# Spatial-gating MLP and bidirectional gated linear attention block with output projection

A Trainium2 kernel in Tile, and a series of changes to it. Each change is traced through the code, then its result is given.

The kernel normalises five blocks of 512 tokens, splits activations and weights into fp16 high and low parts, and projects them on TensorE into PSUM. ScalarE, VectorE and GPSIMD build the gates, the spatial-gating branch and the forward attention state; partial results go to DRAM scratch, and `g_out` reloads them as `L` tiles in reverse order, finishes the backward state in `U`, and fills one of two halves of `OT` for `g_main`. Work is written as Python generators: each `slot` call steps `mains`, `early` and `aux`, starts the new main unit with `next(main)`, and only then issues the matmuls collected in `late`. Tiles share a few buffers per tag, such as one for `"th"`, two for `"ok"`, `"tr"` and `"hT"`, and six for `"W"`. Tile adds the semaphores, so correctness rests on the order in which the generators place writes, reads and tile reuse.

## The inputs

The reference program's inputs, by name, type and shape:

~~~text
x_prompt: float32 [1, 512, 1024]
x_sample: float32 [1, 2048, 1024]
norm_pre: float32 [1, 1024]
w_in: float32 [1, 1024, 3104]
w_sp: float32 [1, 4, 128, 128]
b_sp: float32 [1, 4, 128]
g_v_a: float32 [1, 512]
w_gk_fwd: float32 [1, 16, 256]
b_gk_fwd: float32 [1, 256]
w_gk_bwd: float32 [1, 16, 256]
b_gk_bwd: float32 [1, 256]
g_norm_b: float32 [1, 128]
w_out: float32 [1, 1024, 1024]
norm_post: float32 [1, 1024]
~~~

## The kernel

This version passes the check below.

~~~python
from contextlib import ExitStack
import concourse.bass as bass
import concourse.tile as tile
from concourse import bass_isa, mybir
from concourse._compat import with_exitstack
from concourse.masks import make_identity
F32 = mybir.dt.float32
F32R = mybir.dt.float32r
F16 = mybir.dt.float16
I32 = mybir.dt.int32
AF = mybir.ActivationFunctionType
ALU = mybir.AluOpType
AX = mybir.AxisListType
P = 128
D = 1024
KC = 8
BT = 512
NB = 5
H = 4
DK = 64
EPS = 1e-6
GN = 16.0
COL_U, COL_V, COL_Z, COL_Q, COL_VB, COL_ZB, COL_LR = 0, 512, 1024, 1536, 2048, 2560, 3072
XS = 1024.0
WS = 16384.0
VS = 512.0
@with_exitstack
def tile_hybrid_gmlp_gla(ctx: ExitStack, tc: tile.TileContext, x_prompt, x_sample, norm_pre, w_in,
                         w_sp, b_sp, g_v_a, w_gk_fwd, b_gk_fwd, w_gk_bwd, b_gk_bwd, g_norm_b,
                         w_out, norm_post, y_prompt, y_sample):
    nc = tc.nc
    PSUM = bass.MemoryType.PSUM
    cp = ctx.enter_context(tc.tile_pool(name="const", bufs=1))
    wp = ctx.enter_context(tc.tile_pool(name="wpool", bufs=6))
    hp = ctx.enter_context(tc.tile_pool(name="hpool", bufs=2))
    bp = ctx.enter_context(tc.tile_pool(name="big", bufs=3))
    xp = ctx.enter_context(tc.tile_pool(name="xpool", bufs=2))
    tp = ctx.enter_context(tc.tile_pool(name="temps", bufs=1))
    sp = ctx.enter_context(tc.tile_pool(name="small", bufs=3))
    dp = ctx.enter_context(tc.tile_pool(name="scratch", bufs=1, space=bass.MemoryType.DRAM))
    pj = ctx.enter_context(tc.tile_pool(name="ps_proj", bufs=2, space=PSUM))
    pt = ctx.enter_context(tc.tile_pool(name="ps_tr", bufs=2, space=PSUM))
    psx = ctx.enter_context(tc.tile_pool(name="ps_sc", bufs=1, space=PSUM))
    po = ctx.enter_context(tc.tile_pool(name="ps_out", bufs=2, space=PSUM))
    def xrows(t, n):
        if t < 512:
            return x_prompt[0, t:t + n, :]
        return x_sample[0, t - 512:t - 512 + n, :]
    def yrows(t, n):
        if t < 512:
            return y_prompt[0, t:t + n, :]
        return y_sample[0, t - 512:t - 512 + n, :]
    scr = [dp.tile([P, 4, 5, BT], F32, name=f"scr{b}", tag=f"scr{b}") for b in range(NB)]
    ident = cp.tile([P, P], F32, name="ident")
    make_identity(nc, ident)
    neghalf = cp.tile([P, 4], F32, name="neghalf")
    nc.vector.memset(neghalf, -0.5)
    npre = cp.tile([P, KC], F32, name="npre")
    nc.sync.dma_start(out=npre, in_=norm_pre[0].rearrange("(k p) -> p k", p=P))
    anp = cp.tile([P, KC], F32, name="anp")
    nc.scalar.activation(anp, npre, AF.Abs)
    ones1 = cp.tile([1, P], F32, name="ones1")
    nc.vector.memset(ones1, 1.0)
    early, mains, aux, late = [], [], [], []
    def step(tasks, rev=False):
        for g in list(reversed(tasks) if rev else tasks):
            if next(g, "end") == "end":
                tasks.remove(g)
    def slot(main=None, new=(), first=(), rev=False, bg=0):
        early.extend(first)
        aux.extend(new)
        step(mains)
        step(early)
        step(aux, rev)
        work(bg)
        if main is not None:
            mains.append(main)
            next(main)
        for f in late:
            f()
        late.clear()
    hT = [None] * NB
    def x_square(xt, junk, name):
        ms = sp.tile([P, 1], F32, name=f"xms{name}", tag="xms", bufs=4)
        nc.scalar.activation(junk, xt, AF.Square, accum_out=ms)
        return ms
    def x_scale(ms):
        nc.vector.tensor_scalar(ms, ms, 1.0 / (D * XS * XS), EPS / (XS * XS), op0=ALU.mult, op1=ALU.add)
        nc.gpsimd.tensor_tensor(ms, ms, neghalf[:, 0:1], op=ALU.pow)
        return ms
    def x_split(b, i, xs, xt, ms):
        nc.scalar.activation(xs[:, 0, :], xt, AF.Copy, scale=ms)
        nc.vector.scalar_tensor_tensor(xs[:, 1, :], xt, ms, xs[:, 0, :], op0=ALU.mult, op1=ALU.subtract)
    def x_transpose(b, i, xs):
        for a in range(2):
            nc.sync.dma_start_transpose(out=hT[b][:, :, a, i * P:(i + 1) * P], in_=xs[:, a, :])
    def g_xprep(b, i, brief=False):
        xt = xp.tile([P, D], F32, name=f"x{b}_{i}", tag="x")
        nc.sync.dma_start(out=xt, in_=xrows(b * BT + i * P, P))
        yield
        xs = xp.tile([P, 2, D], F16, name=f"xs{b}_{i}", tag="x")
        ms = x_scale(x_square(xt, xs[:, 0, :], f"{b}_{i}"))
        if not brief:
            yield
        x_split(b, i, xs, xt, ms)
        yield
        if i == 0:
            hT[b] = hp.tile([P, KC, 2, BT], F16, name=f"hT{b}", tag="hT")
        x_transpose(b, i, xs)
    def x0_transpose(i, xt):
        trs = []
        for j in range(2):
            tr = pt.tile([P, 4, P], F32, name=f"xtr{i}_{j}", tag="tr")
            for k in range(4):
                nc.tensor.transpose(tr[:, k, :], xt[:, (4 * j + k) * P:(4 * j + k + 1) * P], ident)
            trs.append(tr)
        return trs
    def x0_hi(i, trs):
        for j in range(2):
            nc.scalar.activation(hT[0][:, 4 * j:4 * j + 4, 0, i * P:(i + 1) * P], trs[j], AF.Copy)
    def x0_lo(i, trs, j):
        nc.vector.tensor_tensor(hT[0][:, 4 * j:4 * j + 4, 1, i * P:(i + 1) * P], trs[j],
                                hT[0][:, 4 * j:4 * j + 4, 0, i * P:(i + 1) * P], op=ALU.subtract)
    def pow2_below(m2, name):
        nc.vector.tensor_scalar(m2, m2, 1e-30, None, op0=ALU.max)
        e = sp.tile([m2.shape[0], 1], F32, name=f"e_{name}", tag=f"s_e{m2.shape[0]}", bufs=2)
        nc.vector.tensor_scalar(e.bitcast(I32), m2.bitcast(I32), 0x7F800000, None, op0=ALU.bitwise_and)
        return e
    def row_bound(mx, name):
        nc.vector.tensor_tensor(mx, mx, anp, op=ALU.mult)
        m1 = sp.tile([P, 1], F32, name=f"m1_{name}", tag="s_m1", bufs=2)
        nc.vector.tensor_reduce(m1, mx, axis=AX.X, op=ALU.max)
        return m1
    def all_max(m1, name):
        m2 = sp.tile([P, 1], F32, name=f"m2_{name}", tag="s_m2", bufs=2)
        nc.gpsimd.partition_all_reduce(m2, m1, channels=P, reduce_op=bass_isa.ReduceOp.max)
        return m2
    def scales(e, name):
        inv = sp.tile([P, 1], F32, name=f"inv_{name}", tag="s_inv", bufs=2)
        nc.vector.reciprocal(inv, e)
        nps = sp.tile([P, KC], F32, name=f"nps_{name}", tag="s_nps", bufs=3)
        nc.vector.tensor_scalar(nps, npre, inv, WS, op0=ALU.mult, op1=ALU.mult)
        ev = cp.tile([P, 1], F32, name=f"ev_{name}")
        nc.vector.tensor_scalar(ev, e, 1.0 / (XS * WS), None, op0=ALU.mult)
        return nps, ev
    w_rows = w_in[0].rearrange("(k p) c -> p k c", p=P)
    def split_k(hi, lo, r, s):
        nc.scalar.activation(hi, r, AF.Copy, scale=s)
        nc.vector.scalar_tensor_tensor(lo, r, s, hi, op0=ALU.mult, op1=ALU.subtract)
    raws, rawt, W, EV, EVH = {}, {}, {}, {}, {}
    def wload(col, name, where, halves=(0, 1)):
        if 0 in halves:
            pool, tag = (wp, "W") if where == "W" else (hp, "hT")
            r = pool.tile([P, KC, 512], F32, name=f"raw_{name}", tag=tag)
            raws[name] = [r[:, k, :] for k in range(KC)]
            rawt[name] = r
        for j in halves:
            nc.sync.dma_start(out=rawt[name][:, 4 * j:4 * j + 4, :], in_=w_rows[:, 4 * j:4 * j + 4, col:col + 512])
    def g_wprep(name):
        mx = sp.tile([P, KC], F32, name=f"mx_{name}", tag="s_mx", bufs=2)
        pool, tag = (pt, "tr") if name == "zb" else (po, "ok")
        junk = pool.tile([P, 512], F32, name=f"absj_{name}", tag=tag)
        for k in range(0, KC, 2):
            nc.scalar.activation(junk, raws[name][k], AF.Abs, accum_out=mx[:, k:k + 1])
            if name == "zb" and k in (0, 4):
                nc.scalar.activation(junk, raws[name][k + 1], AF.Abs, accum_out=mx[:, k + 1:k + 2])
            else:
                nc.vector.tensor_reduce(mx[:, k + 1:k + 2], raws[name][k + 1], axis=AX.X, op=ALU.max,
                                        apply_absolute_value=True)
            yield
        m2 = all_max(row_bound(mx, name), name)
        yield
        nps, EV[name] = scales(pow2_below(m2, name), name)
        EVH[name] = cp.tile([P, 1], F32, name=f"evh_{name}")
        nc.gpsimd.tensor_scalar(EVH[name], EV[name], DK ** -0.5 if name == "qk" else 0.5, None, op0=ALU.mult)
        w = wp.tile([P, KC, 2, 512], F16, name=f"w_{name}", tag="W")
        W[name] = w
        pool_k = () if name == "zb" else (2, 5)
        for k in pool_k:
            nc.gpsimd.tensor_tensor(raws[name][k], raws[name][k], nps[:, k:k + 1].to_broadcast([P, 512]), op=ALU.mult)
        if pool_k:
            yield
        for n, k in enumerate([k for k in range(KC) if k not in pool_k]):
            split_k(w[:, k, 0, :], w[:, k, 1, :], raws[name][k], nps[:, k:k + 1])
            yield
            if pool_k and n % 3 == 2:
                k = pool_k[n // 3]
                nc.scalar.activation(w[:, k, 0, :], raws[name][k], AF.Copy)
                nc.gpsimd.tensor_tensor(w[:, k, 1, :], raws[name][k], w[:, k, 0, :], op=ALU.subtract)
                yield
    background = []
    def work(n):
        for _ in range(n):
            while background and next(background[0], "end") == "end":
                background.pop(0)
    def load_lr():
        raws["lr"] = tp.tile([P, KC, 32], F32, name="raw_lr", tag="ga")
        nc.sync.dma_start(out=raws["lr"], in_=w_rows[:, :, COL_LR:COL_LR + 32])
    def g_wprep_lr():
        r = raws["lr"]
        mx = sp.tile([P, KC], F32, name="mx_lr", tag="s_mx", bufs=2)
        nc.vector.tensor_reduce(mx, r, axis=AX.X, op=ALU.max, apply_absolute_value=True)
        m2 = all_max(row_bound(mx, "lr"), "lr")
        yield
        nps, EV["lr"] = scales(pow2_below(m2, "lr"), "lr")
        w = cp.tile([P, KC, 64], F16, name="w_lr")
        W["lr"] = w
        nc.vector.tensor_tensor(r, r, nps.rearrange("p (k o) -> p k o", o=1).to_broadcast([P, KC, 32]), op=ALU.mult)
        nc.scalar.activation(w[:, :, 0:32], r, AF.Copy)
        nc.vector.tensor_tensor(w[:, :, 32:64], r, w[:, :, 0:32], op=ALU.subtract)
    C = {}
    def load_consts():
        C["wsp_raw"] = tp.tile([P, H, P], F32, name="wsp_raw", tag="pr")
        nc.sync.dma_start(out=C["wsp_raw"], in_=w_sp[0].rearrange("h i j -> i h j"))
        C["gk_raw"] = tp.tile([16, 2, H, DK], F32, name="gk_raw", tag="kt")
        nc.sync.dma_start(out=C["gk_raw"][:, 0], in_=w_gk_fwd[0].rearrange("r (h d) -> r h d", d=DK))
        nc.sync.dma_start(out=C["gk_raw"][:, 1], in_=w_gk_bwd[0].rearrange("r (h d) -> r h d", d=DK))
        bgk = C["bgk"] = cp.tile([P, H], F32, name="bgk")
        nc.sync.dma_start(out=bgk[0:64], in_=b_gk_fwd[0].rearrange("(h p) -> p h", p=DK))
        nc.sync.dma_start(out=bgk[64:128], in_=b_gk_bwd[0].rearrange("(h p) -> p h", p=DK))
        bsp = C["bsp"] = cp.tile([P, H, P], F32, name="bsp")
        nc.sync.dma_start(out=bsp, in_=b_sp[0].partition_broadcast(P))
        gv = C["gv"] = cp.tile([P, H], F32, name="gv")
        nc.sync.dma_start(out=gv, in_=g_v_a[0].rearrange("(h p) -> p h", p=P))
        gnorm = C["gnorm"] = cp.tile([P, 1], F32, name="gnorm")
        nc.sync.dma_start(out=gnorm, in_=g_norm_b[0].rearrange("(p o) -> p o", o=1))
    def g_consts():
        jlec = cp.tile([P, P], F32, name="jlec")
        nc.gpsimd.memset(jlec, 1.0)
        nc.gpsimd.affine_select(out=jlec, in_=jlec, compare_op=ALU.is_ge, fill=0.0, base=0,
                                pattern=[[1, P]], channel_multiplier=-1)
        C["jmask"] = jlec.bitcast(I32).rearrange("p (o c) -> p o c", o=1).to_broadcast([P, H, P])
        C["smask"] = smask = cp.tile([P, 2 * BT], F16, name="smask")
        nc.gpsimd.memset(smask, 1.0)
        nc.gpsimd.memset(smask.rearrange("p (c t) -> p c t", t=P)[:, :, 0:1], 0.0)
        gk_hi = tp.tile([16, 2, H, DK], F32R, name="gk_hi", tag="ob")
        nc.scalar.activation(gk_hi, C["gk_raw"], AF.Copy)
        gk_lo = tp.tile([16, 2, H, DK], F32R, name="gk_lo", tag="S")
        nc.gpsimd.tensor_tensor(gk_lo, C["gk_raw"], gk_hi.bitcast(F32), op=ALU.subtract)
        wgs = tp.tile([P, H, 2, DK], F32, name="wgs", tag="t3")
        nc.gpsimd.memset(wgs, 0.0)
        yield
        for d in range(2):
            for j, part in enumerate((gk_hi, gk_lo, gk_hi)):
                r0 = 64 * d + 16 * j
                nc.sync.dma_start(out=wgs[r0:r0 + 16, :, d, :], in_=part[:, d].bitcast(F32))
        yield
        wg = C["wg"] = cp.tile([P, H, 2, DK], F32R, name="wg")
        nc.vector.tensor_copy(wg, wgs)
    def g_consts_sp():
        m_sp = sp.tile([P, 1], F32, name="m_sp", tag="s_m1", bufs=2)
        nc.vector.tensor_reduce(m_sp, C["wsp_raw"], axis=AX.XY, op=ALU.max, apply_absolute_value=True)
        m2 = all_max(m_sp, "sp")
        yield
        e_sp = pow2_below(m2, "sp")
        s_sp = sp.tile([P, 1], F32, name="s_sp", tag="s_inv", bufs=2)
        nc.vector.reciprocal(s_sp, e_sp)
        nc.vector.tensor_scalar(s_sp, s_sp, WS, None, op0=ALU.mult)
        nc.vector.tensor_scalar(C["gv"], C["gv"], e_sp, 1.0 / (WS * VS), op0=ALU.mult, op1=ALU.mult)
        wtr = pt.tile([P, H, P], F32, name="wtr", tag="tr")
        def mm():
            for h in range(H):
                nc.tensor.transpose(wtr[:, h, :], C["wsp_raw"][:, h, :], ident)
        late.append(mm)
        yield
        wspT = C["wspT"] = cp.tile([P, H, 2, P], F16, name="wspT")
        split_k(wspT[:, :, 0, :], wspT[:, :, 1, :], wtr, s_sp)
    ab = cp.tile([P, 2, 4 * NB, H], F32, name="ab")
    wst = cp.tile([P, 4 * NB, H], F32, name="wst")
    U = cp.tile([P, H, P], F32, name="U")
    def proj_tok(b, i, w, name):
        ps = pj.tile([P, 512], F32, name=name, tag="pj")
        n = 0
        for k in range(KC):
            for a, c in ((0, 0), (0, 1), (1, 0)):
                nc.tensor.matmul(ps, lhsT=hT[b][:, k, a, i * P:(i + 1) * P], rhs=w[:, k, c, :],
                                 start=(n == 0), stop=(n == 3 * KC - 1))
                n += 1
        return ps
    def proj_ch(b, w, col, name):
        ps = pj.tile([P, 512], F32, name=name, tag="pj")
        n = 0
        for k in range(KC):
            for a, c in ((0, 0), (1, 0), (0, 1)):
                nc.tensor.matmul(ps, lhsT=w[:, k, c, col:col + P], rhs=hT[b][:, k, a, :],
                                 start=(n == 0), stop=(n == 3 * KC - 1))
                n += 1
        return ps
    va = [None] * NB
    vb = [None] * NB
    QE = [None] * NB
    KE = [None] * NB
    lrs = [None] * NB
    ev_v = [None, None]
    def v_stats(b, i, ps, tag):
        v = tp.tile([P, 512], F32, name=f"vf{b}_{i}", tag=tag)
        for j in range(2):
            hs = slice(256 * j, 256 * (j + 1))
            nc.scalar.activation(v[:, hs], ps[:, hs], AF.Gelu_apprx_tanh, scale=ev_v[j])
        st = sp.tile([P, 6], F32, name=f"vst{b}_{i}", tag="vst")
        nc.vector.bn_stats(st, v)
        mv = sp.tile([P, 2], F32, name=f"vmv{b}_{i}", tag="vmv", bufs=4)
        nc.vector.bn_aggr(mv, st)
        rs = sp.tile([P, 1], F32, name=f"vrs{b}_{i}", tag="vrs", bufs=4)
        nc.vector.tensor_scalar(rs, mv[:, 1:2], 1.0 / (VS * VS), EPS / (VS * VS), op0=ALU.mult, op1=ALU.add)
        nc.gpsimd.tensor_tensor(rs, rs, neghalf[:, 0:1], op=ALU.pow)
        return v, mv, rs
    def v_split(b, i, v, mv, rs):
        if i == 0:
            va[b] = tp.tile([P, 4, 2, 512], F16, name=f"va{b}", tag="va")
        nc.vector.tensor_scalar(v, v, mv[:, 0:1], rs, op0=ALU.subtract, op1=ALU.mult)
        hi, lo = va[b][:, i, 0, :], va[b][:, i, 1, :]
        nc.scalar.activation(hi, v, AF.Copy)
        nc.gpsimd.tensor_tensor(lo, v, hi, op=ALU.subtract)
    def g_v(b, i):
        ps = proj_tok(b, i, W["v"], f"pv{b}_{i}")
        yield
        v = v_stats(b, i, ps, ("gu", "th")[i % 2])
        yield
        v_split(b, i, *v)
    gus = {}
    def g_u(b, h):
        pu = proj_ch(b, W["u"], h * P, f"pu{b}_{h}")
        yield
        gus[b, h] = tp.tile([P, BT], F32, name=f"gu{b}_{h}", tag=("gu", "gm", "ga", "gs")[h] if b == 0 else "gu")
        nc.scalar.activation(gus[b, h], pu, AF.Gelu_apprx_tanh, scale=EV["u"])
    def g_z(b, h):
        pz = proj_ch(b, W["z"], h * P, f"pz{b}_{h}")
        yield
        th = tp.tile([P, 4, P], F32, name=f"th{b}_{h}", tag="th")
        t = th.rearrange("p c t -> p (c t)")
        nc.scalar.activation(t, pz, AF.Tanh, scale=EVH["z"])
        nc.vector.scalar_tensor_tensor(t, t, 1.0, pz, op0=ALU.add, op1=ALU.mult)
        nc.gpsimd.tensor_tensor(t, t, gus[b, h], op=ALU.mult)
        sv = pt.tile([P, 4, P], F32, name=f"sv{b}_{h}", tag="tr")
        def mm():
            for i in range(4):
                for n, (a, c) in enumerate(((0, 0), (0, 1), (1, 0))):
                    nc.tensor.matmul(sv[:, i, :], lhsT=va[b][:, i, a, h * P:(h + 1) * P], rhs=C["wspT"][:, h, c, :],
                                     start=(n == 0), stop=(n == 2))
        late.append(mm)
        yield
        t3 = tp.tile([P, 4, P], F32, name=f"t3{b}_{h}", tag="t3")
        nc.vector.scalar_tensor_tensor(t3, sv, C["gv"][:, h:h + 1],
                                       C["bsp"][:, h:h + 1, :].to_broadcast([P, 4, P]), op0=ALU.mult, op1=ALU.add)
        nc.vector.scalar_tensor_tensor(t3, th, EVH["z"], t3, op0=ALU.mult, op1=ALU.mult)
        yield
        nc.sync.dma_start(out=scr[b][:, :, 4, h * P:(h + 1) * P], in_=t3)
    def g_zb(b, i):
        ps = proj_tok(b, i, W["zb"], f"pzb{b}_{i}")
        yield
        th = tp.tile([P, BT], F32, name=f"tb{b}_{i}", tag=("t3", "kt")[i % 2])
        nc.scalar.activation(th, ps, AF.Tanh, scale=EVH["zb"])
        nc.vector.scalar_tensor_tensor(th, th, 1.0, ps, op0=ALU.add, op1=ALU.mult)
        yield
        nc.sync.dma_start(out=scr[b][:, i, 2, :], in_=th)
    def g_vb(b, i):
        ps = proj_tok(b, i, W["vb"], f"pvb{b}_{i}")
        yield
        if i == 0:
            vb[b] = bp.tile([P, 4, 512], F32, name=f"vb{b}", tag="big8")
        nc.scalar.activation(vb[b][:, i, :], ps, AF.Copy, scale=EV["vb"])
    def g_qk(b, c):
        ps = proj_ch(b, W["qk"], c * P, f"pqk{b}_{c}")
        yield
        dst = QE[b] if c < 2 else KE[b]
        s = EVH["qk"] if c < 2 else EV["qk"]
        for hh in range(2):
            h = 2 * (c % 2) + hh
            for d in range(2):
                o = dst[64 * d:64 * d + 64, h, :]
                nc.vector.scalar_tensor_tensor(o, ps[64 * hh:64 * hh + 64, :], s[64 * d:64 * d + 64], o,
                                               op0=ALU.mult, op1=ALU.mult)
        yield
        if c == 1:
            for i in range(4):
                nc.sync.dma_start(out=scr[b][:, i, 1, :].rearrange("p (h t) -> p h t", t=P),
                                  in_=QE[b][:, :, i * P:(i + 1) * P])
    def g_lr(b):
        plr = pt.tile([P, 4, 64], F32, name=f"plr{b}", tag="tr")
        def mm():
            for i in range(4):
                for k in range(KC):
                    for a in range(2):
                        n = 64 if a == 0 else 32
                        nc.tensor.matmul(plr[:, i, 0:n], lhsT=hT[b][:, k, a, i * P:(i + 1) * P],
                                         rhs=W["lr"][:, k, 0:n], start=(k == 0 and a == 0),
                                         stop=(k == KC - 1 and a == 1))
        late.append(mm)
        yield
        t = tp.tile([P, 4, 2, 2, 16], F32, name=f"lrt{b}", tag="gm")
        nc.scalar.activation(t.rearrange("p i a d r -> p i (a d r)"), plr, AF.Copy, scale=EV["lr"])
        l = tp.tile([P, 4, 2, 16], F32, name=f"lrl{b}", tag="ga")
        nc.vector.tensor_tensor(l, t[:, :, 0], t[:, :, 1], op=ALU.add)
        sk = tp.tile([P, 4, 2, 4, 16], F32, name=f"lrk{b}", tag="gs")
        nc.gpsimd.memset(sk[:, :, :, 3, :], 0.0)
        nc.vector.tensor_copy(sk[:, :, :, 0, :].bitcast(F32R), l)
        nc.gpsimd.tensor_copy(sk[:, :, :, 1, :], sk[:, :, :, 0, :])
        nc.vector.tensor_tensor(sk[:, :, :, 2, :].bitcast(F32R), l, sk[:, :, :, 0, :], op=ALU.subtract)
        tr = pt.tile([P, 4, P], F32, name=f"lrtr{b}", tag="tr")
        def tr_mm():
            for i in range(4):
                nc.tensor.transpose(tr[:, i, :], sk[:, i].rearrange("p d g r -> p (d g r)"), ident)
        late.append(tr_mm)
        yield
        o = tp.tile([P, 4, P], F32R, name=f"lr{b}", tag="lrs")
        nc.scalar.activation(o[0:64], tr[0:64], AF.Copy)
        nc.vector.tensor_copy(o[64:128, :, ::-1], tr[64:128])
        lrs[b] = o
    def g_gates(b):
        A = QE[b] = bp.tile([P, H, BT], F32, name=f"QE{b}", tag="big8")
        M = KE[b] = bp.tile([P, H, BT], F32, name=f"KE{b}", tag="big8")
        def gate(h):
            ps = pt.tile([P, 512], F32, name=f"pg{b}_{h}", tag="tr")
            def mm():
                nc.tensor.matmul(ps, lhsT=C["wg"][:, h].rearrange("p g d -> p (g d)"),
                                 rhs=lrs[b].rearrange("p c t -> p (c t)"), start=True, stop=True)
            late.append(mm)
            return ps
        def evac(h, ps):
            bias = C["bgk"][:, h:h + 1]
            nc.scalar.activation(A[:, h, :], ps, AF.Abs, bias=bias)
            nc.vector.tensor_scalar(M[:, h, :], ps, bias, 0.0, op0=ALU.add, op1=ALU.min)
        pg = [gate(0), gate(1)]
        yield
        evac(0, pg[0])
        evac(1, pg[1])
        pg = [gate(2), gate(3)]
        yield
        evac(2, pg[0])
        evac(3, pg[1])
        nc.scalar.activation(A, A, AF.Exp, scale=-1.0)
        yield
        nc.scalar.activation(A, A, AF.Ln, bias=1.0)
        yield
        Av = A.rearrange("p h (c t) -> p h c t", t=P)
        Mv = M.rearrange("p h (c t) -> p h c t", t=P)
        for h in (0, 2):
            nc.vector.tensor_tensor(M[:, h:h + 2], A[:, h:h + 2], M[:, h:h + 2], op=ALU.subtract)
            nc.vector.tensor_tensor_scan(A[:, h:h + 2].rearrange("p h t -> p (h t)"), C["smask"],
                                         M[:, h:h + 2].rearrange("p h t -> p (h t)"), 0.0, op0=ALU.mult, op1=ALU.add)
            if h == 0:
                yield
        mid = Av[:, :, :, 63:64]
        for h in (0, 2):
            nc.gpsimd.tensor_tensor(Mv[64:128, h:h + 2], Av[64:128, h:h + 2, :, ::-1],
                                    mid[64:128, h:h + 2].to_broadcast([64, 2, 4, P]), op=ALU.subtract)
        nc.vector.tensor_tensor(Mv[0:64], Av[0:64], mid[0:64].to_broadcast([64, H, 4, P]), op=ALU.subtract)
        abv = ab[:, :, 4 * b:4 * b + 4, :].rearrange("p a c (h o) -> p a h c o", o=1)
        nc.vector.tensor_copy(abv[:, 0], mid)
        nc.vector.tensor_tensor(abv[:, 1], Av[:, :, :, 127:128], mid, op=ALU.subtract)
        yield
        nc.scalar.activation(A, M, AF.Exp, scale=-1.0 / GN)
        nc.scalar.activation(M, M, AF.Exp, scale=1.0 / GN)
        abb = ab[:, :, 4 * b:4 * b + 4, :]
        nc.scalar.activation(abb, abb, AF.Exp, scale=-1.0 / GN)
        g0 = 4 * b + (1 if b < 2 else 0)
        g1 = 4 * b + 4
        nc.vector.tensor_tensor(wst[0:64, g0:g1, :], ab[0:64, 0, g0:g1, :], ab[0:64, 1, g0 - 1:g1 - 1, :],
                                op=ALU.mult)
        if b == 0:
            nc.vector.tensor_tensor(wst[64:128, 0:3, :], ab[64:128, 0, 0:3, :], ab[64:128, 1, 1:4, :], op=ALU.mult)
        if b == NB - 1:
            nc.vector.tensor_tensor(wst[64:128, 4:19, :], ab[64:128, 0, 4:19, :], ab[64:128, 1, 5:20, :],
                                    op=ALU.mult)
    def decay_row(rows, g):
        n = rows.stop - rows.start
        return wst[rows, g, :].rearrange("p (h o) -> p h o", o=1).to_broadcast([n, H, P])
    PE_TR = (3, 18, 19)
    def g_gla(b, i):
        g = 4 * b + i
        first = g in (0, 4)
        f, r = slice(0, 64), slice(64, 128)
        tk = slice(i * P, (i + 1) * P)
        X = psx.tile([P, H, P], F32, name=f"X{g}", tag="X")
        Y = psx.tile([P, H, P], F32, name=f"Y{g}", tag="Y")
        kt = tp.tile([P, H, P], F32, name=f"kt{g}", tag="kt")
        on_pe = g in PE_TR
        tr = pt.tile([P, H, P], F32, name=f"ktr{g}", tag="tr") if on_pe else None
        def k_transpose(q):
            d = slice(32 * q, 32 * q + 32)
            for c in range(4):
                nc.vector.transpose(out=kt[32 * c:32 * c + 32, :, d],
                                    in_=KE[b][d, :, i * P + 32 * c:i * P + 32 * c + 32])
        def mm():
            for h in range(H):
                nc.tensor.matmul(X[:, h, :], lhsT=KE[b][f, h, tk], rhs=QE[b][f, h, tk], start=True, stop=True)
                nc.tensor.matmul(Y[:, h, :], lhsT=KE[b][r, h, tk], rhs=QE[b][r, h, tk], start=True, stop=True)
            if on_pe:
                for h in range(H):
                    nc.tensor.transpose(tr[:, h, :], KE[b][:, h, tk], ident)
        late.append(mm)
        if not on_pe:
            k_transpose(0)
            k_transpose(1)
        yield
        pr = tp.tile([P, H, P], F32, name=f"pr{g}", tag="pr")
        nc.scalar.activation(pr, Y, AF.Copy)
        nc.vector.copy_predicated(pr, C["jmask"], X)
        if on_pe:
            nc.scalar.activation(kt, tr, AF.Copy)
        else:
            k_transpose(2)
            k_transpose(3)
        yield
        S = tp.tile([P, H, P], F32, name=f"S{g}", tag="S")
        if first:
            nc.gpsimd.memset(S[f], 0.0)
        else:
            nc.gpsimd.tensor_tensor(S[f], U[f], decay_row(f, g), op=ALU.mult)
        kv = po.tile([P, H, P], F32, name=f"kv{g}", tag="ok")
        o = po.tile([P, H, P], F32, name=f"o{g}", tag="ok")
        def kv_mm():
            for h in range(H):
                nc.tensor.matmul(kv[:, h, :], lhsT=kt[:, h, :], rhs=vb[b][:, i, h * P:(h + 1) * P],
                                 start=True, stop=True)
            for h in range(H):
                nc.tensor.matmul(o[:, h, :], lhsT=pr[:, h, :], rhs=vb[b][:, i, h * P:(h + 1) * P],
                                 start=True, stop=True)
        late.append(kv_mm)
        yield
        if first:
            nc.vector.tensor_copy(U[f], kv[f])
        else:
            nc.vector.tensor_tensor(U[f], kv[f], S[f], op=ALU.add)
        nc.scalar.activation(S[r], kv[r], AF.Copy)
        ob = tp.tile([P, H, P], F32, name=f"ob{g}", tag="ob")
        nc.scalar.activation(ob, o, AF.Copy)
        yield
        nc.sync.dma_start(out=scr[b][:, i, 3, :], in_=S)
        nc.sync.dma_start(out=scr[b][:, i, 0, :], in_=ob)
    wo = {}
    npost = []
    R3 = {}
    def g_wout(n, half, j):
        r = xp.tile([P, 2, 512], F32, name=f"wor{n}_{half}_{j}", tag="x")
        k0 = 4 * half + 2 * j
        nc.sync.dma_start(out=r, in_=w_out[0].rearrange("(k p) c -> p k c", p=P)[:, k0:k0 + 2, n * 512:(n + 1) * 512])
        yield
        if j == 0:
            wo[n, half] = wp.tile([P, 4, 2, 512], F32R, name=f"wo{n}_{half}", tag="W")
        w = wo[n, half]
        hi, lo = w[:, 2 * j:2 * j + 2, 0, :], w[:, 2 * j:2 * j + 2, 1, :]
        if half == 0:
            nc.scalar.activation(hi, r, AF.Copy)
            nc.vector.tensor_tensor(lo, r, hi.bitcast(F32), op=ALU.subtract)
        else:
            nc.scalar.activation(hi, r, AF.Copy, scale=C["gnorm"])
            nc.vector.scalar_tensor_tensor(lo, r, C["gnorm"], hi.bitcast(F32), op0=ALU.mult, op1=ALU.subtract)
    def g_npost():
        for n in range(2):
            t = tp.tile([P, 512], F32, name=f"npost{n}", tag=("lrs", "gs")[n])
            nc.sync.dma_start(out=t, in_=norm_post[0, n * 512:(n + 1) * 512].partition_broadcast(P))
            npost.append(t)
        yield
    order = [3, 2, 1, 0] + list(range(4 * NB - 1, 3, -1))
    NT = len(order)
    def g_out(t, brief=False):
        g = order[t]
        b, i = g // 4, g % 4
        last = g in (3, 4 * NB - 1)
        if t % 3 == 1:
            L = wp.tile([P, 5, 512], F32, name=f"L{g}", tag="W")
        else:
            L = hp.tile([P, 5, 512], F32, name=f"L{g}", tag="hT")
        nc.sync.dma_start(out=L, in_=scr[b][:, i])
        yield
        if not brief:
            yield
        r = slice(64, 128)
        kvb = L[r, 3, :].rearrange("p (h e) -> p h e", e=P)
        if last:
            nc.vector.tensor_copy(U[r], kvb)
            nc.vector.memset(kvb, 0.0)
        else:
            tmp = tp.tile([P, H, P], F32, name=f"ub{g}", tag="ga")
            nc.vector.tensor_tensor(tmp[r], U[r], decay_row(r, g), op=ALU.mult)
            if g not in (0, 4):
                nc.vector.tensor_tensor(U[r], tmp[r], kvb, op=ALU.add)
            nc.scalar.activation(kvb, tmp[r], AF.Copy)
        ps = po.tile([P, H, P], F32, name=f"oi{g}", tag="ok")
        def mm():
            for h in range(H):
                nc.tensor.matmul(ps[:, h, :], lhsT=L[:, 1, h * P:(h + 1) * P], rhs=L[:, 3, h * P:(h + 1) * P],
                                 start=True, stop=True)
        late.append(mm)
        yield
        o = L[:, 0, :].rearrange("p (h e) -> p h e", e=P)
        nc.vector.tensor_tensor(o, o, ps, op=ALU.add)
        sq = tp.tile([P, H, P], F32, name=f"sq{g}", tag="gm")
        ms = sp.tile([P, H], F32, name=f"oms{g}", tag="oms")
        for h in range(H):
            nc.scalar.activation(sq[:, h, :], o[:, h, :], AF.Square, accum_out=ms[:, h:h + 1])
        if not brief:
            yield
        nc.vector.tensor_scalar(ms, ms, 1.0 / P, EPS, op0=ALU.mult, op1=ALU.add)
        nc.gpsimd.tensor_tensor(ms, ms, neghalf, op=ALU.pow)
        OT = R3["OT"][:, t % 2]
        oa = L[:, 4, :].rearrange("p (k t) -> p k t", t=P)
        nc.scalar.activation(OT[:, 0:4, 0, :], oa, AF.Copy)
        nc.vector.tensor_tensor(OT[:, 0:4, 1, :], oa, OT[:, 0:4, 0, :].bitcast(F32), op=ALU.subtract)
        nc.vector.tensor_scalar(ms, ms, EVH["zb"], None, op0=ALU.mult)
        for h in range(H):
            nc.vector.scalar_tensor_tensor(o[:, h, :], o[:, h, :], ms[:, h:h + 1], L[:, 2, h * P:(h + 1) * P],
                                           op0=ALU.mult, op1=ALU.mult)
        ot = tp.tile([P, H, P], F32, name=f"ot{g}", tag="ot")
        for q in range(4):
            for c in range(4):
                nc.vector.transpose(out=ot[32 * c:32 * c + 32, :, 32 * q:32 * q + 32],
                                    in_=o[32 * q:32 * q + 32, :, 32 * c:32 * c + 32])
        yield
        nc.scalar.activation(OT[:, 4:8, 0, :], ot, AF.Copy)
        nc.gpsimd.tensor_tensor(OT[:, 4:8, 1, :], ot, OT[:, 4:8, 0, :].bitcast(F32), op=ALU.subtract)
    ys = {}
    def g_main(t, n):
        g = order[t]
        OT = R3["OT"][:, t % 2]
        ps = pj.tile([P, 512], F32, name=f"py{g}_{n}", tag="pj")
        parts = 2 if (t, n) == (NT - 1, 1) else 1
        cols = [slice(j * 512 // parts, (j + 1) * 512 // parts) for j in range(parts)]
        pss = [ps, psx.tile([P, 512], F32, name="py_end", tag="X") if parts > 1 else None]
        for cs, bank in zip(cols, pss):
            m = 0
            for k in range(KC):
                w = wo[n, k // 4]
                for a, c in ((0, 0), (0, 1), (1, 0)):
                    nc.tensor.matmul(bank[:, cs], lhsT=OT[:, k, a, :], rhs=w[:, k % 4, c, cs],
                                     start=(m == 0), stop=(m == 3 * KC - 1))
                    m += 1
        if n == 0:
            if t == 0:
                R3["xres"] = tp.tile([P, 2, D], F32, name="xres", tag="va")
            nc.sync.dma_start(out=R3["xres"][:, t % 2, :], in_=xrows(g * P, P))
        yield
        if n == 0:
            ys[g] = (xp.tile([P, D], F32, name=f"y{g}", tag="x"), sp.tile([P, 3], F32, name=f"yms{g}", tag="yms"))
        y, ms = ys[g]
        junk = tp.tile([P, 512], F16, name=f"junk{g}_{n}", tag="gu")
        for j, cs in enumerate(cols):
            nc.scalar.activation(junk[:, cs], pss[j][:, cs], AF.Square, accum_out=ms[:, n + j:n + j + 1])
            nc.vector.tensor_tensor(y[:, n * 512:(n + 1) * 512][:, cs], pss[j][:, cs], npost[n][:, cs], op=ALU.mult)
            if j:
                nc.vector.tensor_tensor(ms[:, 0:1], ms[:, 0:1], ms[:, 1:2], op=ALU.add)
        if n == 0:
            return
        r = sp.tile([P, 1], F32, name=f"yr{g}", tag="yr")
        nc.vector.tensor_tensor(r, ms[:, 0:1], ms[:, parts:parts + 1], op=ALU.add)
        nc.vector.tensor_scalar(r, r, 1.0 / D, EPS, op0=ALU.mult, op1=ALU.add)
        nc.gpsimd.tensor_tensor(r, r, neghalf[:, 0:1], op=ALU.pow)
        if t < NT - 1:
            yield
        for n in range(2):
            cs = slice(n * 512, (n + 1) * 512)
            nc.vector.scalar_tensor_tensor(y[:, cs], y[:, cs], r, R3["xres"][:, t % 2, cs], op0=ALU.mult, op1=ALU.add)
            if t == NT - 1:
                nc.sync.dma_start(out=yrows(g * P, P)[:, cs], in_=y[:, cs])
        if t < NT - 1:
            yield
            nc.sync.dma_start(out=yrows(g * P, P), in_=y)
    ctx.enter_context(tc.manual_schedule())
    hT[0] = hp.tile([P, KC, 2, BT], F16, name="hT0", tag="hT")
    W["v"] = wp.tile([P, KC, 2, 512], F16, name="w_v", tag="W")
    x01 = []
    rawv = []
    def load_v(j):
        r = bp.tile([P, KC, 256], F32, name=f"raw_v{j}", tag="big8")
        for k in (0, 4):
            nc.sync.dma_start(out=r[:, k:k + 4, :], in_=w_rows[:, k:k + 4, COL_V + 256 * j:COL_V + 256 * (j + 1)])
        rawv.append(r)
    def load_x(i):
        xt = xp.tile([P, D], F32, name=f"x0_{i}", tag="x")
        nc.sync.dma_start(out=xt, in_=xrows(i * P, P))
        x01.append(xt)
    load_x(0)
    load_v(0)
    load_x(1)
    x23 = bp.tile([P, 2, D], F32, name="x23", tag="big8")
    nc.sync.dma_start(out=x23, in_=x_prompt[0, 2 * P:4 * P, :].rearrange("(i p) c -> p i c", p=P))
    xs0 = [x01[0], x01[1], x23[:, 0, :], x23[:, 1, :]]
    load_v(1)
    load_lr()
    wload(COL_ZB, "zb", "W", (0,))
    def sq0(i):
        return x_square(xs0[i].rearrange("p (k c) -> p k c", c=P), hT[0][:, :, 0, i * P:(i + 1) * P], f"0_{i}")
    def maxv(j, k, mx):
        nc.vector.tensor_reduce(mx[:, k:k + 4], rawv[j][:, k:k + 4, :], axis=AX.X, op=ALU.max,
                                apply_absolute_value=True)
    pv = [po.tile([P, 512], F32, name="pv0_0", tag="ok"), po.tile([P, 512], F32, name="pv0_1", tag="ok"),
          psx.tile([P, 512], F32, name="pv0_2", tag="X"), psx.tile([P, 512], F32, name="pv0_3", tag="Y")]
    def v0_mm(i, j, k):
        cs = slice(256 * j, 256 * (j + 1))
        for n, (a, c) in enumerate(((0, 0), (0, 1), (1, 0))):
            nc.tensor.matmul(pv[i][:, cs], lhsT=hT[0][:, k, a, i * P:(i + 1) * P], rhs=W["v"][:, k, c, cs],
                             start=(k == 0 and n == 0), stop=(k == KC - 1 and n == 2))
    def v0_split(j, k, nps):
        cs = slice(256 * j, 256 * (j + 1))
        split_k(W["v"][:, k, 0, cs], W["v"][:, k, 1, cs], rawv[j][:, k, :], nps[:, k:k + 1])
    ms0 = x_scale(sq0(0))
    mx = sp.tile([P, KC], F32, name="mx_v0", tag="s_mx", bufs=2)
    maxv(0, 0, mx)
    nc.scalar.activation(xs0[0], xs0[0], AF.Copy, scale=ms0)
    t0 = x0_transpose(0, xs0[0])
    maxv(0, 4, mx)
    x0_hi(0, t0)
    m1 = row_bound(mx, "v0")
    tm = pv[3][0:1, 0:P]
    nc.tensor.transpose(tm, m1, ident)
    x0_lo(0, t0, 0)
    ms1 = sq0(1)
    m2 = sp.tile([1, 1], F32, name="m2_v0", tag="s_m21", bufs=1)
    nc.vector.tensor_reduce(m2, tm, axis=AX.X, op=ALU.max)
    e1 = pow2_below(m2, "v0")
    eb = pv[3][:, 256:257]
    nc.tensor.matmul(eb, lhsT=ones1, rhs=e1, start=True, stop=True)
    x0_lo(0, t0, 1)
    e0 = sp.tile([P, 1], F32, name="e_v0", tag="s_e128", bufs=2)
    nc.vector.tensor_copy(e0, eb)
    nps, ev_v[0] = scales(e0, "v0")
    x_scale(ms1)
    ms2 = sq0(2)
    nc.vector.tensor_scalar(xs0[1], xs0[1], ms1, None, op0=ALU.mult)
    x_scale(ms2)
    for k in range(KC):
        v0_split(0, k, nps)
        v0_mm(0, 0, k)
        if k == 3:
            t1 = x0_transpose(1, xs0[1])
    def x0_split(i, ms):
        xs = xp.tile([P, 2, D], F16, name=f"xs0_{i}", tag="x")
        x_split(0, i, xs, xs0[i], ms)
        x_transpose(0, i, xs)
    x0_split(2, ms2)
    ms3 = sq0(3)
    x0_hi(1, t1)
    x_scale(ms3)
    x0_lo(1, t1, 0)
    x0_lo(1, t1, 1)
    for k in range(KC):
        v0_mm(1, 0, k)
    x0_split(3, ms3)
    wload(COL_ZB, "zb", "W", (1,))
    load_consts()
    wload(COL_VB, "vb", "W")
    mx = sp.tile([P, KC], F32, name="mx_v1", tag="s_mx", bufs=2)
    for k in range(4, KC):
        nc.scalar.activation(W["v"][:, k, 0, 256:512], rawv[1][:, k, :], AF.Abs, accum_out=mx[:, k:k + 1])
    maxv(1, 0, mx)
    m2 = all_max(row_bound(mx, "v1"), "v1")
    nps, ev_v[1] = scales(pow2_below(m2, "v1"), "v1")
    for i in (2, 3):
        for k in range(KC):
            v0_mm(i, 0, k)
    for k in range(KC):
        v0_split(1, k, nps)
    lrw = g_wprep_lr()
    next(lrw)
    background.append(g_wprep("zb"))
    work(4)
    next(lrw, None)
    work(1)
    consts = g_consts()
    next(consts)
    next(consts)
    def v1_mm(i):
        for k in range(KC):
            v0_mm(i, 1, k)
    work(8)
    vst = []
    for i in range(4):
        v1_mm(i)
        if i < 2:
            vst.append(v_stats(0, i, pv[i], ("gu", "th")[i]))
    def g_v0_stats():
        for i in (2, 3):
            vst.append(v_stats(0, i, pv[i], ("S", "ob")[i - 2]))
        yield
    def g_v0_split(i):
        yield
        if i > 1:
            yield
        v_split(0, i, *vst[i])
    b = 0
    aux.extend([consts] + [g_v0_split(i) for i in range(4)])
    early.append(g_lr(b))
    slot()
    wload(COL_Q, "qk", "hT")
    wload(COL_U, "u", "W")
    background.extend(g_wprep(name) for name in ("vb", "qk", "u", "z"))
    slot(g_zb(b, 0), new=[g_v0_stats()], bg=1)
    slot(g_zb(b, 1), first=[g_gates(b)], bg=5)
    slot(g_zb(b, 2), bg=4)
    slot(g_zb(b, 3), bg=4)
    slot(g_vb(b, 0), bg=4)
    slot(g_vb(b, 1), new=[g_consts_sp()], bg=5)
    slot(g_vb(b, 2), bg=6)
    wload(COL_Z, "z", "hT")
    slot(g_vb(b, 3), bg=2)
    slot(g_qk(b, 0), bg=2)
    slot(g_qk(b, 2), bg=3)
    slot(g_qk(b, 1), bg=6)
    slot(g_qk(b, 3), bg=5)
    slot(g_u(b, 0), new=[g_gla(b, 0)], bg=3)
    slot(g_u(b, 1), new=[g_xprep(1, 0)], bg=3)
    slot(g_u(b, 2), new=[g_gla(b, 1)], bg=3)
    slot(g_u(b, 3), new=[g_xprep(1, 1)], bg=4)
    slot(g_z(b, 0), new=[g_gla(b, 2)])
    slot(g_z(b, 1), new=[g_xprep(1, 2)])
    slot(g_z(b, 2), new=[g_gla(b, 3)])
    slot(g_z(b, 3), new=[g_xprep(1, 3, brief=True)])
    for b in range(1, NB):
        units = ([g_v(b, i) for i in range(4)] + [g_zb(b, i) for i in range(4)] + [g_vb(b, i) for i in range(4)]
                 + [g_qk(b, c) for c in (0, 2, 1, 3)] + [f(b, h) for h in range(H) for f in (g_u, g_z)])
        extra = {}
        gates = {0: [g_lr(b)], 4: [g_gates(b)]}
        if b == 1:
            gates = {3: [g_lr(b)], 6: [g_gates(b)]}
        def at(s, *gens):
            extra.setdefault(s, []).extend(gens)
        for i, s in enumerate((16, 18, 20, 22)):
            at(s, g_gla(b, i))
        if b < NB - 1:
            for i, s in enumerate((1, 6, 11, 15)):
                at(s, g_xprep(b + 1, i))
        else:
            for s, (n, half, j) in ((4, (0, 0, 0)), (5, (0, 0, 1)), (8, (0, 1, 0)), (9, (0, 1, 1)),
                                    (22, (1, 0, 0)), (22, (1, 0, 1)), (23, (1, 1, 0)), (23, (1, 1, 1))):
                at(s, g_wout(n, half, j))
            at(14, g_npost())
            at(17, g_out(0))
            at(19, g_out(1))
        for s, u in enumerate(units):
            if b == NB - 1 and s == 17:
                R3["OT"] = wp.tile([P, 2, KC, 2, P], F32R, name="OT", tag="W")
            slot(u, new=extra.get(s, ()), first=gates.get(s, ()))
    for s in range(2 * NT):
        t, n = s // 2, s % 2
        new = []
        if s == 0:
            new = [g_out(2, brief=True), g_out(3)]
        elif n == 0 and t + 3 < NT:
            new = [g_out(t + 3)]
        slot(g_main(t, n), new=new, rev=s > 2)
    for _ in range(4):
        slot()
_INS = ["x_prompt", "x_sample", "norm_pre", "w_in", "w_sp", "b_sp", "g_v_a", "w_gk_fwd", "b_gk_fwd",
        "w_gk_bwd", "b_gk_bwd", "g_norm_b", "w_out", "norm_post"]
_OUTS = [((1, 512, 1024), "float32"), ((1, 2048, 1024), "float32")]
def kernel(**inputs):
    import numpy as _np
    import concourse.bacc as _bacc
    import concourse.tile as _tile
    from concourse import mybir as _mybir
    from concourse.bass_utils import run_bass_kernel_spmd as _run
    nc = _bacc.Bacc("TRN2", target_bir_lowering=False, num_devices=1)
    arrays, args = {}, []
    for name in _INS:
        a = _np.ascontiguousarray(inputs[name])
        arrays[f"in_{name}_dram"] = a
        args.append(nc.dram_tensor(f"in_{name}_dram", a.shape, _mybir.dt.from_np(a.dtype), kind="ExternalInput").ap())
    for i, (shape, dtype) in enumerate(_OUTS):
        dt = _mybir.dt.from_np(_np.dtype(dtype))
        args.append(nc.dram_tensor(f"out_{i}_dram", shape, dt, kind="ExternalOutput").ap())
    with _tile.TileContext(nc) as tc:
        tile_hybrid_gmlp_gla(tc, *args)
    r = _run(nc, [arrays], core_ids=[0])
    got = tuple(r.results[0][f"out_{i}_dram"] for i in range(len(_OUTS)))
    return got
~~~

## The check

Each version is built for the chip and then run in the instruction-level simulator with its race detector on. The run must end, and the outputs must be finite and agree with the reference within bounds. A version can fail by a data race (a PSUM bank conflict among them), a semaphore race, a deadlock, NaN or inf, wrong values, a read of memory that it has not written, or a refusal by the build. The simulator fills memory that was never written with NaN and refuses most reads of bytes that still belong to an earlier tile. Tile gives a tile its slot at its first write; tiles of one tag take their slots in the order in which the code first writes them, while other ready work may be reordered; a deadlock over slots is found when the kernel is built.

## Change 1, to the kernel above

~~~diff
--- before.py
+++ after.py
@@ -66,12 +66,15 @@
         for g in list(reversed(tasks) if rev else tasks):
             if next(g, "end") == "end":
                 tasks.remove(g)
-    def slot(main=None, new=(), first=(), rev=False, bg=0):
+    def slot(main=None, new=(), first=(), rev=False, auxfirst=False, bg=0):
         early.extend(first)
         aux.extend(new)
-        step(mains)
+        if auxfirst:
+            step(aux, rev)
+        step(mains, True)
         step(early)
-        step(aux, rev)
+        if not auxfirst:
+            step(aux, rev)
         work(bg)
         if main is not None:
             mains.append(main)
@@ -555,7 +558,9 @@
         yield
     order = [3, 2, 1, 0] + list(range(4 * NB - 1, 3, -1))
     NT = len(order)
-    def g_out(t, brief=False):
+    OT_PE = ()
+    def g_out(t, waits=(2, 1, 1, 1, 1)):
+        waits = iter(waits)
         g = order[t]
         b, i = g // 4, g % 4
         last = g in (3, 4 * NB - 1)
@@ -564,8 +569,7 @@
         else:
             L = hp.tile([P, 5, 512], F32, name=f"L{g}", tag="hT")
         nc.sync.dma_start(out=L, in_=scr[b][:, i])
-        yield
-        if not brief:
+        for _ in range(next(waits)):
             yield
         r = slice(64, 128)
         kvb = L[r, 3, :].rearrange("p (h e) -> p h e", e=P)
@@ -578,39 +582,52 @@
             if g not in (0, 4):
                 nc.vector.tensor_tensor(U[r], tmp[r], kvb, op=ALU.add)
             nc.scalar.activation(kvb, tmp[r], AF.Copy)
+        for _ in range(next(waits)):
+            yield
         ps = po.tile([P, H, P], F32, name=f"oi{g}", tag="ok")
         def mm():
             for h in range(H):
                 nc.tensor.matmul(ps[:, h, :], lhsT=L[:, 1, h * P:(h + 1) * P], rhs=L[:, 3, h * P:(h + 1) * P],
                                  start=True, stop=True)
         late.append(mm)
-        yield
+        for _ in range(next(waits)):
+            yield
         o = L[:, 0, :].rearrange("p (h e) -> p h e", e=P)
         nc.vector.tensor_tensor(o, o, ps, op=ALU.add)
         sq = tp.tile([P, H, P], F32, name=f"sq{g}", tag="gm")
         ms = sp.tile([P, H], F32, name=f"oms{g}", tag="oms")
         for h in range(H):
             nc.scalar.activation(sq[:, h, :], o[:, h, :], AF.Square, accum_out=ms[:, h:h + 1])
-        if not brief:
-            yield
         nc.vector.tensor_scalar(ms, ms, 1.0 / P, EPS, op0=ALU.mult, op1=ALU.add)
         nc.gpsimd.tensor_tensor(ms, ms, neghalf, op=ALU.pow)
+        for _ in range(next(waits)):
+            yield
         OT = R3["OT"][:, t % 2]
         oa = L[:, 4, :].rearrange("p (k t) -> p k t", t=P)
-        nc.scalar.activation(OT[:, 0:4, 0, :], oa, AF.Copy)
-        nc.vector.tensor_tensor(OT[:, 0:4, 1, :], oa, OT[:, 0:4, 0, :].bitcast(F32), op=ALU.subtract)
         nc.vector.tensor_scalar(ms, ms, EVH["zb"], None, op0=ALU.mult)
         for h in range(H):
             nc.vector.scalar_tensor_tensor(o[:, h, :], o[:, h, :], ms[:, h:h + 1], L[:, 2, h * P:(h + 1) * P],
                                            op0=ALU.mult, op1=ALU.mult)
-        ot = tp.tile([P, H, P], F32, name=f"ot{g}", tag="ot")
-        for q in range(4):
-            for c in range(4):
-                nc.vector.transpose(out=ot[32 * c:32 * c + 32, :, 32 * q:32 * q + 32],
-                                    in_=o[32 * q:32 * q + 32, :, 32 * c:32 * c + 32])
-        yield
-        nc.scalar.activation(OT[:, 4:8, 0, :], ot, AF.Copy)
-        nc.gpsimd.tensor_tensor(OT[:, 4:8, 1, :], ot, OT[:, 4:8, 0, :].bitcast(F32), op=ALU.subtract)
+        nc.scalar.activation(OT[:, 0:4, 0, :], oa, AF.Copy)
+        nc.gpsimd.tensor_tensor(OT[:, 0:4, 1, :], oa, OT[:, 0:4, 0, :].bitcast(F32), op=ALU.subtract)
+        if t in OT_PE:
+            ot = pt.tile([P, H, P], F32, name=f"otr{g}", tag="tr")
+            def tr_mm():
+                for h in range(H):
+                    nc.tensor.transpose(ot[:, h, :], o[:, h, :], ident)
+            late.append(tr_mm)
+        else:
+            ot = tp.tile([P, H, P], F32, name=f"ot{g}", tag="ot")
+            for q in range(4):
+                for c in range(4):
+                    nc.vector.transpose(out=ot[32 * c:32 * c + 32, :, 32 * q:32 * q + 32],
+                                        in_=o[32 * q:32 * q + 32, :, 32 * c:32 * c + 32])
+            nc.scalar.activation(OT[:, 4:8, 0, :], ot, AF.Copy)
+        for _ in range(next(waits)):
+            yield
+        if t in OT_PE:
+            nc.scalar.activation(OT[:, 4:8, 0, :], ot, AF.Copy)
+        nc.vector.tensor_tensor(OT[:, 4:8, 1, :], ot, OT[:, 4:8, 0, :].bitcast(F32), op=ALU.subtract)
     ys = {}
     def g_main(t, n):
         g = order[t]
@@ -836,10 +853,14 @@
         t, n = s // 2, s % 2
         new = []
         if s == 0:
-            new = [g_out(2, brief=True), g_out(3)]
-        elif n == 0 and t + 3 < NT:
-            new = [g_out(t + 3)]
-        slot(g_main(t, n), new=new, rev=s > 2)
+            new = [g_out(2, (1, 1, 1, 0, 1)), g_out(3, (1, 1, 1, 1, 1))]
+        elif s == 2:
+            new = [g_out(4, (2, 0, 1, 1, 1))]
+        elif n == 1 and 5 <= t + 4 < NT:
+            new = [g_out(t + 4)]
+        if s == 1:
+            next(aux[-2])
+        slot(g_main(t, n), new=new)
     for _ in range(4):
         slot()
 _INS = ["x_prompt", "x_sample", "norm_pre", "w_in", "w_sp", "b_sp", "g_v_a", "w_gk_fwd", "b_gk_fwd",
~~~

The change steps mains newest first in every slot, splits g_out into stages timed by a waits tuple, and re-times the g_out starts. Two things are to be checked: whether tiles sharing the single-slot tags gu, th and t3 keep their contents until their last reader under the new order, and whether each half of OT is complete before its g_main and unchanged until those matmuls have read it.

Pool `temps` has `bufs=1`, so tag `"th"` has one buffer. `g_z` writes `th` by its Tanh and last reads it one step later, in the second `t3` line. For b = 0 the `g_z` calls stand in consecutive slot calls; `"gu"` is safe there, because each h has its own tag. In the call with `g_z(b, 2)`, `step(mains, True)` runs the Tanh step of `g_z(0, 1)` before the `t3` step of `g_z(0, 0)`.

That Tanh waits for the buffer held by the `th` of `g_z(0, 0)`. Its VectorE line on `t` and `pz` waits for the Tanh. By its name `tc.manual_schedule()` keeps code order, and VectorE is strict FIFO (the Trainium skill, "PSUM — Partial Sum Buffer"), so the read that frees the buffer queues behind that line. The circle closes. The two `"tr"` buffers hold both `sv` tiles, so `g_gla(0, 3)`, with 3 in `PE_TR`, waits too.

`OT` holds: `g_out(2)` writes half 0 at s = 2 and 3, between `g_main(0, 1)` at 1 and `g_main(2, 0)` at 4. From T = 5 the writes at 2T - 2 and 2T - 1 precede `g_main(T, 0)` at 2T.

Verdict: it deadlocks.

Result: the version deadlocked.

~~~text
DeadlockException: Deadlock detected!
Tile th0_1_1597 (needed by I-1598, InstActivation from kernel.py::335) is waiting for a slot of tag 'th' of pool 'temps' (bufs=1); all of that tag's slots are held by th0_0_1536.
Tile ktr3_1621 (needed by I-1675, InstMatmult from kernel.py::494) is waiting for a slot of tag 'tr' of pool 'ps_tr' (bufs=2); all of that tag's slots are held by sv0_0_1540, sv0_1_1601.
If the tiles on a line above must be live at the same time, raise bufs= for their tag or give some of them another tag.
  line 884, in kernel: with _tile.TileContext(nc) as tc:
~~~

## Change 2, to the kernel above

This one passes the check and is taken as given; a later change starts from it.

~~~diff
--- before.py
+++ after.py
@@ -66,10 +66,10 @@
         for g in list(reversed(tasks) if rev else tasks):
             if next(g, "end") == "end":
                 tasks.remove(g)
-    def slot(main=None, new=(), first=(), rev=False, bg=0):
+    def slot(main=None, new=(), first=(), rev=False, mrev=False, bg=0):
         early.extend(first)
         aux.extend(new)
-        step(mains)
+        step(mains, mrev)
         step(early)
         step(aux, rev)
         work(bg)
@@ -555,7 +555,9 @@
         yield
     order = [3, 2, 1, 0] + list(range(4 * NB - 1, 3, -1))
     NT = len(order)
-    def g_out(t, brief=False):
+    OT_PE = ()
+    def g_out(t, waits=(2, 1, 1, 1, 1)):
+        waits = iter(waits)
         g = order[t]
         b, i = g // 4, g % 4
         last = g in (3, 4 * NB - 1)
@@ -564,8 +566,7 @@
         else:
             L = hp.tile([P, 5, 512], F32, name=f"L{g}", tag="hT")
         nc.sync.dma_start(out=L, in_=scr[b][:, i])
-        yield
-        if not brief:
+        for _ in range(next(waits)):
             yield
         r = slice(64, 128)
         kvb = L[r, 3, :].rearrange("p (h e) -> p h e", e=P)
@@ -578,39 +579,52 @@
             if g not in (0, 4):
                 nc.vector.tensor_tensor(U[r], tmp[r], kvb, op=ALU.add)
             nc.scalar.activation(kvb, tmp[r], AF.Copy)
+        for _ in range(next(waits)):
+            yield
         ps = po.tile([P, H, P], F32, name=f"oi{g}", tag="ok")
         def mm():
             for h in range(H):
                 nc.tensor.matmul(ps[:, h, :], lhsT=L[:, 1, h * P:(h + 1) * P], rhs=L[:, 3, h * P:(h + 1) * P],
                                  start=True, stop=True)
         late.append(mm)
-        yield
+        for _ in range(next(waits)):
+            yield
         o = L[:, 0, :].rearrange("p (h e) -> p h e", e=P)
         nc.vector.tensor_tensor(o, o, ps, op=ALU.add)
         sq = tp.tile([P, H, P], F32, name=f"sq{g}", tag="gm")
         ms = sp.tile([P, H], F32, name=f"oms{g}", tag="oms")
         for h in range(H):
             nc.scalar.activation(sq[:, h, :], o[:, h, :], AF.Square, accum_out=ms[:, h:h + 1])
-        if not brief:
-            yield
         nc.vector.tensor_scalar(ms, ms, 1.0 / P, EPS, op0=ALU.mult, op1=ALU.add)
         nc.gpsimd.tensor_tensor(ms, ms, neghalf, op=ALU.pow)
+        for _ in range(next(waits)):
+            yield
         OT = R3["OT"][:, t % 2]
         oa = L[:, 4, :].rearrange("p (k t) -> p k t", t=P)
-        nc.scalar.activation(OT[:, 0:4, 0, :], oa, AF.Copy)
-        nc.vector.tensor_tensor(OT[:, 0:4, 1, :], oa, OT[:, 0:4, 0, :].bitcast(F32), op=ALU.subtract)
         nc.vector.tensor_scalar(ms, ms, EVH["zb"], None, op0=ALU.mult)
         for h in range(H):
             nc.vector.scalar_tensor_tensor(o[:, h, :], o[:, h, :], ms[:, h:h + 1], L[:, 2, h * P:(h + 1) * P],
                                            op0=ALU.mult, op1=ALU.mult)
-        ot = tp.tile([P, H, P], F32, name=f"ot{g}", tag="ot")
-        for q in range(4):
-            for c in range(4):
-                nc.vector.transpose(out=ot[32 * c:32 * c + 32, :, 32 * q:32 * q + 32],
-                                    in_=o[32 * q:32 * q + 32, :, 32 * c:32 * c + 32])
-        yield
-        nc.scalar.activation(OT[:, 4:8, 0, :], ot, AF.Copy)
-        nc.gpsimd.tensor_tensor(OT[:, 4:8, 1, :], ot, OT[:, 4:8, 0, :].bitcast(F32), op=ALU.subtract)
+        nc.scalar.activation(OT[:, 0:4, 0, :], oa, AF.Copy)
+        nc.gpsimd.tensor_tensor(OT[:, 0:4, 1, :], oa, OT[:, 0:4, 0, :].bitcast(F32), op=ALU.subtract)
+        if t in OT_PE:
+            ot = pt.tile([P, H, P], F32, name=f"otr{g}", tag="tr")
+            def tr_mm():
+                for h in range(H):
+                    nc.tensor.transpose(ot[:, h, :], o[:, h, :], ident)
+            late.append(tr_mm)
+        else:
+            ot = tp.tile([P, H, P], F32, name=f"ot{g}", tag="ot")
+            for q in range(4):
+                for c in range(4):
+                    nc.vector.transpose(out=ot[32 * c:32 * c + 32, :, 32 * q:32 * q + 32],
+                                        in_=o[32 * q:32 * q + 32, :, 32 * c:32 * c + 32])
+            nc.scalar.activation(OT[:, 4:8, 0, :], ot, AF.Copy)
+        for _ in range(next(waits)):
+            yield
+        if t in OT_PE:
+            nc.scalar.activation(OT[:, 4:8, 0, :], ot, AF.Copy)
+        nc.vector.tensor_tensor(OT[:, 4:8, 1, :], ot, OT[:, 4:8, 0, :].bitcast(F32), op=ALU.subtract)
     ys = {}
     def g_main(t, n):
         g = order[t]
@@ -836,10 +850,14 @@
         t, n = s // 2, s % 2
         new = []
         if s == 0:
-            new = [g_out(2, brief=True), g_out(3)]
-        elif n == 0 and t + 3 < NT:
-            new = [g_out(t + 3)]
-        slot(g_main(t, n), new=new, rev=s > 2)
+            new = [g_out(2, (1, 1, 1, 0, 1)), g_out(3, (1, 1, 1, 1, 1))]
+        elif s == 2:
+            new = [g_out(4, (2, 0, 1, 1, 1))]
+        elif n == 1 and 5 <= t + 4 < NT:
+            new = [g_out(t + 4)]
+        if s == 1:
+            next(aux[-2])
+        slot(g_main(t, n), new=new, mrev=s > 2)
     for _ in range(4):
         slot()
 _INS = ["x_prompt", "x_sample", "norm_pre", "w_in", "w_sp", "b_sp", "g_v_a", "w_gk_fwd", "b_gk_fwd",
~~~

## Change 3, to the kernel above

~~~diff
--- before.py
+++ after.py
@@ -720,6 +720,7 @@
     ms2 = sq0(2)
     nc.vector.tensor_scalar(xs0[1], xs0[1], ms1, None, op0=ALU.mult)
     x_scale(ms2)
+    nc.gpsimd.tensor_tensor(xs0[2], xs0[2], ms2.to_broadcast([P, D]), op=ALU.mult)
     for k in range(KC):
         v0_split(0, k, nps)
         v0_mm(0, 0, k)
@@ -729,7 +730,12 @@
         xs = xp.tile([P, 2, D], F16, name=f"xs0_{i}", tag="x")
         x_split(0, i, xs, xs0[i], ms)
         x_transpose(0, i, xs)
-    x0_split(2, ms2)
+    xs = xp.tile([P, 2, D], F16, name="xs0_2", tag="x")
+    nc.scalar.activation(xs[:, 0, :], xs0[2], AF.Copy)
+    nc.gpsimd.tensor_tensor(xs[:, 1, :], xs0[2], xs[:, 0, :], op=ALU.subtract)
+    x_transpose(0, 2, xs)
+    mx = sp.tile([P, KC], F32, name="mx_v1", tag="s_mx", bufs=2)
+    maxv(1, 0, mx)
     ms3 = sq0(3)
     x0_hi(1, t1)
     x_scale(ms3)
~~~

The change scales xs0[2] in place on GPSIMD, builds xs0_2 from it by a copy and a subtract, and adds an earlier mx_v1 tile with a maxv(1, 0, mx) call. Two things are to be checked: whether xs0[2] is scaled by ms2 exactly once and only after sq0(2) has read it, and whether the mx that row_bound reads for v1 has all eight columns written.

`ms2 = sq0(2)` is a ScalarE Square that reads `xs0[2]` and accumulates into `ms2`; `x_scale(ms2)` then turns that sum into the scale. The GPSIMD multiply follows both in the code. It overwrites the bytes the Square reads and reads the `ms2` that the `pow` writes, so Tile orders it behind both with semaphores. Afterwards `nc.scalar.activation(xs[:, 0, :], xs0[2], AF.Copy)` carries no scale, and the GPSIMD subtract has none. `x0_split` is now called only for row 3. The row is scaled once, and `xs` holds its fp16 rounding and the remainder.

The first `mx_v1` tile gets columns 0 to 3 and is never read. The later line `mx = sp.tile([P, KC], F32, name="mx_v1", tag="s_mx", bufs=2)` still rebinds `mx`. On that tile the loop `for k in range(4, KC):` writes columns 4 to 7 through `accum_out`, and `maxv(1, 0, mx)` writes 0 to 3, so `row_bound` reads eight written columns. Tag `"s_mx"` has two buffers; this third tile takes that of `mx_v0`, last read in `row_bound(mx, "v0")`.

Verdict: it passes the check.

Result: the version passed the check.

## Change 4, on top of change 2

~~~diff
--- before.py
+++ after.py
@@ -587,8 +587,7 @@
                 nc.tensor.matmul(ps[:, h, :], lhsT=L[:, 1, h * P:(h + 1) * P], rhs=L[:, 3, h * P:(h + 1) * P],
                                  start=True, stop=True)
         late.append(mm)
-        for _ in range(next(waits)):
-            yield
+        yield
         o = L[:, 0, :].rearrange("p (h e) -> p h e", e=P)
         nc.vector.tensor_tensor(o, o, ps, op=ALU.add)
         sq = tp.tile([P, H, P], F32, name=f"sq{g}", tag="gm")
~~~

The change replaces the waits loop after late.append(mm) in g_out with a single yield, so later loops take earlier entries of the tuple. Two things are to be checked: whether g_out(2), under its shifted entries, finishes its half of OT before g_main(2, 0) reads it, and whether the last read of its L tile precedes the load of g_out(5) into that slot.

The tuple now feeds four loops: after the load, before `ps`, before the `OT` writes, and before the last line on `OT[:, 4:8, 1, :]`. `g_out(2)` has (1, 1, 1, 0, 1). It loads at s = 0, updates `U` in the extra step, queues `mm` at s = 1, and adds `ps` at s = 2. The third entry 1 puts its `OT` writes at s = 3, and the fourth entry 0 keeps the last line in that step. `g_main(2, 0)` is issued at s = 4, and the earlier readers of half 0, `g_main(0, 0)` and `g_main(0, 1)`, at s = 0 and 1. So the half is complete in time and not overwritten early. Every other tuple has 1 in its last three entries, so the stages of those calls keep their slot calls.

Loads 2 and 3 take the two `"hT"` buffers at s = 0. At s = 3 `aux.extend(new)` puts `g_out(5)` behind `g_out(2)`, and `rev` is False. The step therefore places the last reads of load 2, on `o`, `oa` and `L[:, 2]`, before the new load. Those reads need nothing from that load, so it simply waits for them.

Verdict: it passes the check.

Result: the version passed the check.

## Change 5, on top of change 4

~~~diff
--- before.py
+++ after.py
@@ -579,15 +579,14 @@
             if g not in (0, 4):
                 nc.vector.tensor_tensor(U[r], tmp[r], kvb, op=ALU.add)
             nc.scalar.activation(kvb, tmp[r], AF.Copy)
-        for _ in range(next(waits)):
-            yield
         ps = po.tile([P, H, P], F32, name=f"oi{g}", tag="ok")
         def mm():
             for h in range(H):
                 nc.tensor.matmul(ps[:, h, :], lhsT=L[:, 1, h * P:(h + 1) * P], rhs=L[:, 3, h * P:(h + 1) * P],
                                  start=True, stop=True)
         late.append(mm)
-        yield
+        for _ in range(next(waits)):
+            yield
         o = L[:, 0, :].rearrange("p (h e) -> p h e", e=P)
         nc.vector.tensor_tensor(o, o, ps, op=ALU.add)
         sq = tp.tile([P, H, P], F32, name=f"sq{g}", tag="gm")
~~~

The change removes the waits loop before g_out's ps tile and puts a waits loop in place of the fixed yield after late.append(mm). Two things are to be checked: whether every g_out, including those given their own waits tuples, reads ps only after late has issued its matmuls, and whether each half of OT is complete before its g_main reads it.

The `U` update and `late.append(mm)` now share a step, and the second entry of `waits` separates `mm` from the add. The default tuple has 1 there, one slot call. `g_out(2)` also has 1, but it is stepped twice at s = 1: `next(aux[-2])` appends `mm`, then `step(aux, rev)` in the slot call resumes at `nc.vector.tensor_tensor(o, o, ps, op=ALU.add)`. `for f in late:` runs afterwards, so `ps` has no writer yet. Both `"ok"` buffers went to kv and o of `g_gla(4, 3)` at s = 0, and the add reads such bytes; a chip would add stale sums. `g_out(4)` has 0 in that entry, so it repeats the fault at s = 4, later in the same strict FIFO VectorE queue (the Trainium skill, "PSUM — Partial Sum Buffer").

`OT` halves are filled early enough, but from `g_out(3)` on they are replaced too soon. `g_out(3)` writes half 1 in `step(aux, rev)` at s = 3, and `next(main)` issues `g_main(1, 1)` after it in that slot call. This gives wrong sums with no refused read, and two slot calls after the unwritten `ps`.

Verdict: it reads memory that it has not written, or goes out of bounds.

Result: the version read memory that it had not written, or went out of bounds.

~~~text
RuntimeError: Attempt to read data for psum tensor oi1_6438 (id: 267) accessed memory that's potentially conflicting with
  - kv19_6376 (line 511, id: 264)
~~~
